# A change to a kernel

A Trainium2 kernel in Tile. Each change is traced through the code before it is run; then its result is given, and at the end why.

## The inputs

From the reference program:

~~~python
D_MODEL = 1024
BATCH = 1
SEQ = 1024
DEPTH = 2
DEC_BATCH = 1
DEC_SEQ = 64
PAST_LEN = 1024
CHUNK = 64
N_EVEN = (DEPTH + 1) // 2
N_ODD = DEPTH // 2
D_POOL = D_MODEL // 2
POOL_WINDOWS = (2, 4, 8, 16)
N_POOL_GROUPS = len(POOL_WINDOWS)
POOL_GROUP = D_POOL // N_POOL_GROUPS
POOL_STATE = max(POOL_WINDOWS) - 1
D_RNN = D_MODEL // 2
N_RNN_BLOCKS = 8
RNN_BLOCK = D_RNN // N_RNN_BLOCKS
CONV_WIDTH = 4
RG_C = 8.0
HEAD_DIM = 64
N_Q_HEADS = D_MODEL // HEAD_DIM
N_KV_HEADS = 4
GROUP = N_Q_HEADS // N_KV_HEADS
WINDOW = 128
N_MEM = 256
N_MEM_HEADS = 4
MEM_HEAD_DIM = D_MODEL // N_MEM_HEADS
D_FF = 4 * D_MODEL
EPS = 1e-6
NEG_INF = -1e30
kernel_name = 'hybrid_stream_pool_rglru_swa_step'
~~~

The reference program's inputs, by name, type and shape:

~~~text
x_prompt: float32 [1, 1024, 1024]
x_sample: float32 [1, 64, 1024]
state_pool: float32 [1, 1, 15, 512]
state_conv: float32 [1, 1, 3, 512]
state_lru: float32 [1, 1, 512]
cache_swa_k: float32 [1, 1, 128, 4, 64]
cache_swa_v: float32 [1, 1, 128, 4, 64]
cache_mem_k: float32 [2, 1, 256, 4, 256]
cache_mem_v: float32 [2, 1, 256, 4, 256]
mem_prompt: float32 [1, 256, 1024]
norm_mix: float32 [2, 1024]
norm_cross: float32 [2, 1024]
norm_mem: float32 [2, 1024]
norm_mlp: float32 [2, 1024]
norm_final: float32 [1024]
w_in_even: float32 [1, 1024, 1536]
conv_w: float32 [1, 4, 512]
conv_b: float32 [1, 512]
w_rg_a: float32 [1, 8, 64, 64]
b_rg_a: float32 [1, 512]
w_rg_x: float32 [1, 8, 64, 64]
b_rg_x: float32 [1, 512]
rg_lambda: float32 [1, 512]
pool_w: float32 [1, 4, 128, 128]
pool_scale: float32 [1, 512]
w_out_even: float32 [1, 1024, 1024]
w_qkv_odd: float32 [1, 1024, 1536]
attn_sinks: float32 [1, 16]
w_o_odd: float32 [1, 1024, 1024]
w_mq: float32 [2, 1024, 1024]
w_mk: float32 [2, 1024, 1024]
w_mv: float32 [2, 1024, 1024]
w_mo: float32 [2, 1024, 1024]
w_up: float32 [2, 1024, 4096]
w_down: float32 [2, 4096, 1024]
~~~

## The kernel

This version passes the check below. Parts that the changes do not touch are left out, as marked.

~~~python
from contextlib import ExitStack
import concourse.bass as bass
import concourse.tile as tile
from concourse import mybir
from concourse.masks import make_identity
F32 = mybir.dt.float32
F32R = mybir.dt.float32r
AF = mybir.ActivationFunctionType
OP = mybir.AluOpType
AX = mybir.AxisListType
D = 1024
KC = D // 128
NT1 = 512
NT2 = 576
T = NT1 + NT2
WIDTH = (NT1, NT2)
START = (0, NT1)
# ... lines 18 to 25 left out
def body(ctx, tc, I, O):
    nc = tc.nc
    act, dve, pool, pe = nc.scalar, nc.vector, nc.gpsimd, nc.tensor
    PSUM = bass.MemoryType.PSUM
    def dram(t, offset, ap):
        return bass.AP(tensor=t.tensor, offset=t.offset + offset, ap=ap)
    def f32(ap):
        return ap.bitcast(F32)
    const = ctx.enter_context(tc.tile_pool(name="const", bufs=1))
    xpool = ctx.enter_context(tc.tile_pool(name="xp", bufs=1))
    wst = ctx.enter_context(tc.tile_pool(name="wst", bufs=2))
    wpp = ctx.enter_context(tc.tile_pool(name="wpp", bufs=3))
# ... lines 38 to 45 stand in the diff
    def mm_bank():
        return bank(ps_mm, "mm")
    def s_bank():
        return bank(ps_s, "s")
    def t_bank():
        return bank(ps_t, "t")
    def cols(w, c0, n, k0=0, nk=KC):
        ncols = w.shape[-1]
        return [(slice(0, 128), None, dram(w, k0 * 128 * ncols + c0, [[ncols, 128], [128 * ncols, nk], [1, n]]))]
    def q_cols(w, p, g):
        ncols = w.shape[-1]
        return [(slice(0, 128), h, dram(w, (8 * p + 4 * h + g) * 64, [[ncols, 128], [128 * ncols, KC], [1, 64]]))
                for h in range(2)]
    def o_rows(w, n):
        ncols = w.shape[-1]
        out = []
        for h in range(2):
            for p in range(2):
                src = dram(w, (8 * p + 4 * h) * 64 * ncols + n * 128, [[ncols, 64], [64 * ncols, 4], [1, 128]])
                out.append((slice(64 * h, 64 * h + 64), p, src))
# ... lines 66 to 95 left out
        for pg in range(8):
# ... lines 97 to 101 left out
    class Weights:
        def __init__(self):
            self.loaded, self.split, self.used = 0, 0, 0
            self.stage, self.tiles = {}, {}
        def load(self):
            if self.loaded >= len(plan):
                return
            key, kind, pieces = plan[self.loaded]
            st = wst.tile([128, 1024], F32, tag="st", name="st")
            for rows, part, src in pieces:
                if kind == "n":
                    dst = st.rearrange("p (k n) -> p k n", n=128)
                elif kind == "d":
                    dst = st.rearrange("p (k n) -> p k n", n=256)
                elif kind == "q":
                    dst = st.rearrange("p (k h n) -> p k h n", h=2, n=64)[:, :, part]
                else:
                    dst = st.rearrange("p (q k n) -> p q k n", q=2, n=128)[rows, part]
# ... lines 120 to 122 left out
        def do_split(self):
# ... lines 124 to 126 left out
            wt = wpp.tile([128, 2, 1024], F32R, tag="wp", name="wp")
            act.activation(wt[:, 0], st, AF.Copy)
            dve.tensor_tensor(wt[:, 1], st, f32(wt[:, 0]), OP.subtract)
            self.tiles[self.split] = wt
            self.split += 1
        def ahead(self):
            while self.split < min(self.used + 2, len(plan)):
                while self.loaded < min(self.split + 2, len(plan)):
                    self.load()
                self.do_split()
            while self.loaded < min(self.split + 2, len(plan)):
                self.load()
        def get(self, key):
            assert plan[self.used][0] == key, (plan[self.used][0], key)
            if self.used not in self.tiles:
                self.ahead()
            wt = self.tiles.pop(self.used)
            self.used += 1
            n = 256 if plan[self.used - 1][1] == "d" else 128
            return wt.rearrange("p a (k n) -> p a k n", n=n)
    W = Weights()
    def product(ps, small, big):
        terms = small + big
        for i, (a, b) in enumerate(terms):
            pe.matmul(ps, a, b, start=i == 0, stop=i == len(terms) - 1)
    def dense(ps, wt, c0, nk, rhs):
        small, big = [], []
        for k in range(nk):
            h, l = rhs(k)
            wh, wl = wt[:, 0, k, c0:c0 + 128], wt[:, 1, k, c0:c0 + 128]
            small += [(wl, h), (wh, l)]
            big.append((wh, h))
        product(ps, small, big)
    def split(h, l, src, on_act=True):
        if on_act:
            act.activation(h, src, AF.Copy)
        else:
# ... lines 164 to 174 stand in the diff
        def rhs(self, c0, n):
            return lambda k: self.at(k, c0, n)
    ident = const.tile([128, 128], F32, name="ident")
    make_identity(nc, ident)
    ones = const.tile([128, 1], F32, name="ones")
    dve.memset(ones, 1.0)
    mhalf = const.tile([128, 8], F32, name="mhalf")
# ... lines 182 to 189 stand in the diff
            self.s, self.g = s, g
            self.n = WIDTH[s]
            self.pair = Pair() if pair else None
            self.out = None if pair else [hpp.tile([128, 4, NT2], F32, tag="hp", name="yT") for _ in range(2)]
            if pair:
                self.ss = nrm.tile([128, NT2], F32, tag="ss", name="ss", bufs=1)
            else:
                self.ss = hpp.tile([128, 4, NT2], F32, tag="hp", name="ssT")[:, 0]
        def chunk(self, c):
            xc, n = x[self.s][c], self.n
            g = gcol[:, c, self.g:self.g + 1]
            if self.pair is not None:
                h, l = self.pair.at(c, 0, n)
                act.activation(h, xc, AF.Copy, scale=g)
                dve.scalar_tensor_tensor(l, xc, g, f32(h), OP.mult, OP.subtract)
            else:
                act.activation(self.out[c // 4][:, c % 4, :n], xc, AF.Copy, scale=g)
# ... lines 207 to 225 left out
        def rows(self):
            n = self.n
            self.rb = nrm.tile([128, NT2], F32, tag="rb", name="rb", bufs=2)
            ps = t_bank()
            for b in range(4):
                pe.transpose(ps[:, 128 * b:128 * b + 128], self.rc[:, b:b + 1].to_broadcast([128, 128]), ident)
            act.activation(self.rb[:, :512], ps, AF.Copy)
            if n > 512:
                ps = t_bank()
                pe.transpose(ps[:, :64], self.rc[:64, 4:5].to_broadcast([64, 128]), ident[:64, :64])
                act.activation(self.rb[:, 512:n], ps[:, :64], AF.Copy)
    def load_vectors(p):
        v1 = p.tile([NCOL, D], F32, name="v1")
        for i, nm in ((G_MIX, "norm_mix"), (G_CROSS, "norm_cross"), (G_MEM, "norm_mem"), (G_MLP, "norm_mlp")):
            pool.dma_start(v1[i:i + 2], I[nm])
        pool.dma_start(v1[G_FIN:G_FIN + 1], I["norm_final"][None, :])
        v2 = p.tile([NV, 512], F32, name="v2")
        for i, ap in ((V_CONVW, I["conv_w"][0]), (V_CONVB, I["conv_b"]), (V_BA, I["b_rg_a"]), (V_BX, I["b_rg_x"]),
                      (V_LAM, I["rg_lambda"]), (V_PSC, I["pool_scale"]), (V_SCONV, I["state_conv"][0, 0]),
# ... lines 245 to 251 stand in the diff
            pe.transpose(ps[:, c * NCOL:(c + 1) * NCOL], v1[:, c * 128:(c + 1) * 128], ident[:NCOL, :NCOL])
        dve.tensor_copy(gcol.rearrange("p a b -> p (a b)"), ps[:, :KC * NCOL])
        ps = t_bank()
        for c in range(4):
            pe.transpose(ps[:, c * NV:(c + 1) * NV], v2[:, c * 128:(c + 1) * 128], ident[:NV, :NV])
        dve.tensor_copy(vcol.rearrange("p a b -> p (a b)"), ps[:, :4 * NV])
    def load_x(s):
        xp = I["x_prompt"][0]
        xs = I["x_sample"][0]
        nat = []
        for b in range(4):
            if b % 2 == 0:
                t = hpp.tile([128, 4, NT2], F32, tag="hp", name="xn").rearrange("p a b -> p (a b)")
            nat.append(t[:, b % 2 * D:b % 2 * D + D])
            pool.dma_start(nat[b], xp[START[s] + 128 * b:START[s] + 128 * b + 128, :])
        if s:
            t = hpp.tile([128, 4, NT2], F32, tag="hp", name="xn").rearrange("p a b -> p (a b)")
            nat.append(t[:, :D])
            pool.dma_start(nat[4][:64], xs)
# ... lines 271 to 282 left out
    def memory_kv(p):
        mn = p.tile([128, 2, D], F32, tag="kv", name="memn", bufs=2)
# ... lines 285 to 301 left out
        for l in range(2):
# ... lines 303 to 308 left out
            for j in range(4):
                kv = p.tile([128, 2, 2, 2, 256], F32R, tag="kv", name="kv", bufs=2)
                for which, wname, oname in ((0, "w_mk", "mem_k_p"), (1, "w_mv", "mem_v_p")):
                    nat = p.tile([128, 2, 256], F32, tag="mnat", name="mnat", bufs=2)
# ... lines 313 to 332 left out
                kv = p.tile([128, 2, 2, 2, 256], F32R, tag="kv", name="kv", bufs=2)
# ... lines 334 to 348 left out
    class Mixer:
        def __init__(self, p, queue):
            self.p, self.queue, self.owner = p, queue, {}
            self.y, self.jobs, self.open = [None, None], [[], []], [True, False]
            pwH = p.tile([128, 4, 128], F32R, name="pwH")
            pwL = p.tile([128, 4, 128], F32R, name="pwL")
            st = p.tile([128, 4, 128], F32, tag="gst", name="gst", bufs=1)
            pool.dma_start(st, I["pool_w"][0].rearrange("g c e -> c g e"))
            split(pwH, pwL, st)
            self.pw = (pwH, pwL)
            self.gw = []
            for gi, nm in enumerate(("w_rg_a", "w_rg_x")):
                gH = p.tile([128, 4, 128], F32R, name=f"gwH{gi}")
                gL = p.tile([128, 4, 128], F32R, name=f"gwL{gi}")
                st = p.tile([128, 4, 128], F32, tag="gst", name="gst", bufs=1)
                dve.memset(st, 0.0)
                wv = I[nm][0].rearrange("(c h) i j -> h i c j", h=2)
                for h in range(2):
                    pool.dma_start(st[64 * h:64 * h + 64, :, 64 * h:64 * h + 64], wv[h])
                split(gH, gL, st)
                self.gw.append((gH, gL))
            self.inv = p.tile([128, 16], F32, name="inv")
            pool.iota(self.inv, pattern=[[1, 16]], base=1, channel_multiplier=0, allow_small_or_imprecise_dtypes=True)
            self.invc = p.tile([128, 4, 16], F32, name="invc")
            for g in range(4):
                dve.tensor_scalar(self.invc[:, g], self.inv, float(2 << g), None, op0=OP.min)
            dve.reciprocal(self.invc, self.invc)
            self.decay()
            self.tail_x = p.tile([128, 4, 3], F32, name="tail_x")
            self.tail_p = p.tile([128, 4, 15], F32, name="tail_p")
            self.tail_h = p.tile([128, 4], F32, name="tail_h")
            self.state = p.tile([128, 2, 4, 19], F32, name="state")
# ... lines 381 to 529 left out
        def pool_chunk(self, s, g, U):
# ... lines 531 to 542 left out
            for k in range(g + 1):
# ... lines 544 to 546 left out
                cur, lo = nxt, lo + st
# ... lines 548 to 551 left out
            win = 2 << g
            for o, n, q in self.pieces(s):
                at = o + 15 * (q + 1)
# ... lines 555 to 577 left out
        def states(self):
            p = self.p
            for q, suffix in ((0, "p"), (1, "s")):
# ... lines 581 to 584 left out
                act.activation(o, ps[:19], AF.Copy)
                pool.dma_start(O["pool_" + suffix][0, 0], o[0:15])
                pool.dma_start(O["conv_" + suffix][0, 0], o[15:18])
                pool.dma_start(O["lru_" + suffix][0], o[18:19])
    class Job:
        done = False
    class Queue:
        def __init__(self):
            self.jobs = []
        def add(self, job):
            self.jobs.append(job)
        def step(self, n=1):
            for _ in range(n):
                for job in list(self.jobs):
                    said = next(job.gen, "end")
                    if said == "end":
                        job.done = True
                        self.jobs.remove(job)
                    if said is None:
                        break
        def drain(self):
            while self.jobs:
                self.step()
    def project_back(s, key, pair, after=None, queue=None):
        for n in range(8):
            wt = W.get((key, n))
            for b0, bn in BLOCKS[s]:
                ps = mm_bank()
                dense(ps[:, :bn], wt, 0, KC, pair.rhs(b0, bn))
                xs = x[s][n][:, b0:b0 + bn]
                dve.tensor_tensor(xs, xs, ps[:, :bn], OP.add)
            W.ahead()
            if queue is not None:
                queue.step(2)
            if after is not None:
                after(n)
    def cross(l, s, norm, p):
        n = WIDTH[s]
        o = None
        kvt, st = {}, {}
        def load_kv(j, which, q):
            if j < 4 and q <= s:
                tag = "kv"[which] + str(q)
                t = p.tile([128, 2, 2, 256], F32R, tag=tag, name=tag, bufs=1 if tag == "v1" else 2)
                pool.dma_start(t, kvd[l, q, j][:, which])
                kvt[j, which, q] = t
        def query(j):
            qh = p.tile([128, 2, NT2], F32R, tag="qh", name="qh", bufs=1)
            ql = p.tile([128, 2, NT2], F32R, tag="ql", name="ql", bufs=1)
            for c in range(2):
                wt = W.get((("mq", l, s), 2 * j + c))
                pss = []
                for b0, bn in BLOCKS[s]:
                    ps = mm_bank()
                    dense(ps[:, :bn], wt, 0, KC, norm.pair.rhs(b0, bn))
                    pss.append((b0, bn, ps))
                if j == 0 and c == 0:
                    norm.columns()
                    norm.rows()
                W.ahead()
                for b0, bn, ps in pss:
                    q32 = p.tile([128, 512], F32, tag="q32", name="q32", bufs=2)
# ... lines 647 to 653 left out
        def scores(j):
            qh, ql = st["q", j]
            ps_of = []
            for q, bl in groups:
                kv = kvt[j, 0, q]
                ps = s_bank()
                for i, (t0, m) in enumerate(bl):
                    small, big = [], []
                    for c in range(2):
                        a, b = qh[:, c, t0:t0 + m], ql[:, c, t0:t0 + m]
                        small += [(b, kv[:, 0, c]), (a, kv[:, 1, c])]
                        big.append((a, kv[:, 0, c]))
                    product(ps[:m, i * 256:(i + 1) * 256], small, big)
                m, k = bl[0][1], len(bl)
                sv = ps.rearrange("p (i m) -> p i m", m=256)
                mx = p.tile([128, 2], F32, tag="mx", name="mx", bufs=3)
                sm = p.tile([128, 2], F32, tag="sm", name="sm", bufs=3)
                pr = p.tile([128, 2, 256], F32, tag="pr", name="pr", bufs=3)
                dve.tensor_reduce(mx[:m, :k], sv[:m, :k], axis=AX.X, op=OP.max, negate=True)
                for i in range(k):
                    act.activation(pr[:m, i], sv[:m, i], AF.Exp, bias=mx[:m, i:i + 1], accum_out=sm[:m, i:i + 1])
                dve.reciprocal(sm[:m, :k], sm[:m, :k])
                for i in range(k):
                    dve.tensor_scalar(pr[:m, i], pr[:m, i], sm[:m, i:i + 1], None, op0=OP.mult)
                ps_of.append(pr)
            st["p", j] = ps_of
        def flip(j):
            prs = st.pop(("p", j))
            th = p.tile([128, 2, NT2], F32R, tag="th", name="th", bufs=1)
            tl = p.tile([128, 2, NT2], F32R, tag="tl", name="tl", bufs=1)
            for m in range(2):
                pt = t_bank()
                for b in range(4):
                    pe.transpose(pt[:, b * 128:(b + 1) * 128], prs[b // 2][:, b % 2, m * 128:(m + 1) * 128], ident)
                split(th[:, m, :512], tl[:, m, :512], pt)
            if s:
                pt = t_bank()
                for m in range(2):
                    pe.transpose(pt[:, m * 64:(m + 1) * 64], prs[2][:64, 0, m * 128:(m + 1) * 128], ident[:64, :64])
                split(th[:, :, 512:], tl[:, :, 512:], pt[:, :128].rearrange("p (m t) -> p m t", m=2))
            st["t", j] = (th, tl)
        def values(j):
            nonlocal o
            if o is None:
                o = Pair()
            th, tl = st.pop(("t", j))
            for c in range(2):
                for q in range(1 + s):
                    t0, m = ((0, 512), (512, 64))[q]
                    kv = kvt[j, 1, q]
                    ps = mm_bank()
                    small, big = [], []
                    for k in range(2):
                        vh, vl = (kv[:, i, k, c * 128:(c + 1) * 128] for i in range(2))
                        a, b = th[:, k, t0:t0 + m], tl[:, k, t0:t0 + m]
                        small += [(vl, a), (vh, b)]
                        big.append((vh, a))
                    product(ps[:, :m], small, big)
                    oh, ol = o.at(2 * j + c, t0, m)
                    split(oh, ol, ps[:, :m])
        for which, q in ((0, 0), (0, 1), (1, 0), (1, 1)):
# ... lines 715 to 729 left out
    def mlp(l, norms, after, p):
        blocks = [(0, 0, 512), (1, 0, 288), (1, 288, 288)]
        for g in range(8):
            us = [p.tile([128, 2, T], F32R, tag="u", name="u", bufs=4) for _ in range(4)]
            wts = {}
            def unit(f, bi):
                s, b0, bn = blocks[bi]
                nm = norms[s]
# ... lines 738 to 746 left out
                at = START[s] + b0
# ... lines 748 to 756 left out
            for m in range(4):
                wt = W.get((("down", l, g), m))
                for i in range(2):
                    c = 2 * m + i
                    for s, b0, bn in blocks:
                        at = START[s] + b0
                        ps = mm_bank()
                        dense(ps[:, :bn], wt, i * 128, 4, lambda k: (us[k][:, 0, at:at + bn], us[k][:, 1, at:at + bn]))
                        xs = x[s][c][:, b0:b0 + bn]
                        dve.tensor_tensor(xs, xs, ps[:, :bn], OP.add)
                    if g == 7:
                        after(c)
                W.ahead()
    class Window:
# ... lines 771 to 801 stand in the diff
                for b0, bn in BLOCKS[s]:
                    ps = mm_bank()
                    dense(ps[:, :bn], wt, 0, KC, norm.pair.rhs(b0, bn))
                    pss.append((b0, bn, ps))
                if i == 0:
                    norm.columns()
# ... lines 808 to 948 stand in the diff
            norm.chunk(c)
        return norm
    def phase(name):
        return tc.tile_pool(name=name, bufs=1, reuse_waits="tile")
    def store_y(norm, p):
        s = norm.s
        norm.columns()
        for b in range(4 + s):
            m = 128 if b < 4 else 64
            y = p.tile([128, D], F32, tag="ysb", name="ysb", bufs=2)
            for h in range(2):
                pt = s_bank()
                for c in range(4):
                    pe.transpose(pt[:m, c * 128:(c + 1) * 128], norm.out[h][:, c, b * 128:b * 128 + m], ident)
                if h == 0:
                    act.activation(y[:m, :512], pt[:m], AF.Copy, scale=norm.rc[:m, b:b + 1])
                else:
                    dve.tensor_scalar(y[:m, 512:], pt[:m], norm.rc[:m, b:b + 1], None, op0=OP.mult)
            dst = O["y_sample"][0] if b == 4 else O["y_prompt"][0, START[s] + 128 * b:START[s] + 128 * b + 128]
            nc.sync.dma_start(dst, y[:m])
    def main():
# ... lines 970 to 973 left out
        with phase("memory") as p:
            todo = [g for s in range(2) for g in (load_x(s),)]
            for i, _ in enumerate(memory_kv(p)):
                for _ in range(5):
                    if todo and next(todo[0], "end") == "end":
                        todo.pop(0)
            assert not todo
        norm = prepared(0, G_MIX)
        with phase("mixer") as p:
            q = Queue()
            mx = Mixer(p, q)
            for _ in mx.project(0, norm):
                q.step(5)
            norm = prepared(1, G_MIX)
            second = mx.project(1, norm)
            for _ in range(2):
                next(second)
                q.step(5)
            while any(not job.done for job in mx.jobs[0]):
                q.step()
            project_back(0, ("out", 0), mx.y[0], None, q)
            mx.open[1] = True
            for _ in second:
                q.step(5)
            c1 = prepared(0, G_CROSS)
            q.drain()
            project_back(1, ("out", 1), mx.y[1])
            mx.states()
        for l in range(2):
            if l == 1:
                with phase("window") as p:
# ... lines 1005 to 1015 stand in the diff
                cross(l, 0, c1, p)
                cross(l, 1, prepared(1, G_CROSS + l), p)
            with phase(f"mlp{l}") as p:
                norms = [None, None]
                def after(c):
                    for s in range(1 + l):
                        if c == 0:
                            norms[s] = Norm(s, G_FIN, pair=False) if l else Norm(s, G_MIX + 1)
                        norms[s].chunk(c)
                mlp(l, [prepared(s, G_MLP + l) for s in range(2)], after, p)
        with phase("end") as p:
# ... lines 1027 to 1029 left out
_INS = ['x_prompt', 'x_sample', 'state_pool', 'state_conv', 'state_lru', 'cache_swa_k', 'cache_swa_v', 'cache_mem_k',
        'cache_mem_v', 'mem_prompt', 'norm_mix', 'norm_cross', 'norm_mem', 'norm_mlp', 'norm_final', 'w_in_even',
        'conv_w', 'conv_b', 'w_rg_a', 'b_rg_a', 'w_rg_x', 'b_rg_x', 'rg_lambda', 'pool_w', 'pool_scale', 'w_out_even',
        'w_qkv_odd', 'attn_sinks', 'w_o_odd', 'w_mq', 'w_mk', 'w_mv', 'w_mo', 'w_up', 'w_down']
_OUTS = [('y_prompt', (1, 1024, 1024)), ('y_sample', (1, 64, 1024)), ('pool_p', (1, 1, 15, 512)),
         ('conv_p', (1, 1, 3, 512)), ('lru_p', (1, 1, 512)), ('swa_k_p', (1, 1, 128, 4, 64)),
         ('swa_v_p', (1, 1, 128, 4, 64)), ('mem_k_p', (2, 1, 256, 4, 256)), ('mem_v_p', (2, 1, 256, 4, 256)),
# ... lines 1037 to 1054 left out
~~~

## The check

Each version is built for the chip and then run in the instruction-level simulator with its race detector on. The run must end, and the outputs must be finite and agree with the reference within bounds. A version can fail by a data race, a semaphore race, a deadlock, NaN or inf, wrong values, a read of memory that it has not written, or a refusal by the build. The simulator fills memory that was never written with NaN and refuses most reads of bytes that still belong to an earlier tile. Tile gives a tile its slot at its first write; tiles of one tag take their slots in the order in which the code first writes them, while other ready work may be reordered; a deadlock over slots is found when the kernel is built.

## Change 1, to the kernel above

~~~diff
--- before.py
+++ after.py
@@ -38,8 +38,8 @@
     hpp = ctx.enter_context(tc.tile_pool(name="hpp", bufs=8))
     nrm = ctx.enter_context(tc.tile_pool(name="nrm", bufs=1))
     scr = ctx.enter_context(tc.tile_pool(name="scr", bufs=1, space=bass.MemoryType.DRAM))
-    ps_mm = ctx.enter_context(tc.tile_pool(name="ps_mm", bufs=3, space=PSUM))
-    ps_s = ctx.enter_context(tc.tile_pool(name="ps_s", bufs=3, space=PSUM))
+    ps_mm = ctx.enter_context(tc.tile_pool(name="ps_mm", bufs=2, space=PSUM))
+    ps_s = ctx.enter_context(tc.tile_pool(name="ps_s", bufs=4, space=PSUM))
     ps_t = ctx.enter_context(tc.tile_pool(name="ps_t", bufs=2, space=PSUM))
     def bank(p, tag):
         return p.tile([128, 512], F32, tag=tag, name=tag)
@@ -164,11 +164,14 @@
             dve.tensor_copy(h, src)
         dve.tensor_tensor(l, src, f32(h), OP.subtract)
     class Pair:
-        def __init__(self):
+        def __init__(self, whole=True):
             self.h, self.l = [], []
-            for i in range(2):
-                self.h.append(hpp.tile([128, 4, NT2], F32R, tag="hp", name="hpH"))
-                self.l.append(hpp.tile([128, 4, NT2], F32R, tag="hp", name="hpL"))
+            if whole:
+                self.more()
+                self.more()
+        def more(self):
+            self.h.append(hpp.tile([128, 4, NT2], F32R, tag="hp", name="hpH"))
+            self.l.append(hpp.tile([128, 4, NT2], F32R, tag="hp", name="hpL"))
         def at(self, c, c0=0, n=None, rows=slice(0, 128)):
             n = NT2 - c0 if n is None else n
             return (self.h[c // 4][rows, c % 4, c0:c0 + n], self.l[c // 4][rows, c % 4, c0:c0 + n])
@@ -182,8 +185,8 @@
     dve.memset(mhalf, -0.5)
     gcol = const.tile([128, KC, NCOL], F32, name="gcol")
     vcol = const.tile([128, 4, NV], F32, name="vcol")
-    sink = const.tile([128, 8], F32, name="sink")
-    nsink = const.tile([128, 8], F32, name="nsink")
+    sink = const.tile([128, 2, 8], F32, name="sink")
+    nsink = const.tile([128, 2, 8], F32, name="nsink")
     x = [[xpool.tile([128, WIDTH[s]], F32, name=f"x{s}_{c}") for c in range(KC)] for s in range(2)]
     class Norm:
         def __init__(self, s, g, pair=True):
@@ -245,7 +248,9 @@
                       (V_SLRU, I["state_lru"][0]), (V_SPOOL, I["state_pool"][0, 0])):
             pool.dma_start(v2[i:i + ap.shape[0]], ap)
         for h in range(2):
-            pool.dma_start(sink[64 * h:64 * h + 64], dram(I["attn_sinks"], h, [[0, 64], [2, 8]]))
+            pool.dma_start(sink[64 * h:64 * h + 64, 0], dram(I["attn_sinks"], h, [[0, 64], [2, 8]]))
+        for c in range(4):
+            dve.tensor_copy(sink[:, 1, 2 * c:2 * c + 2], sink[:, 0, 2 * (c ^ 1):2 * (c ^ 1) + 2])
         dve.tensor_scalar(nsink, sink, -1.0, None, op0=OP.mult)
         ps = t_bank()
         for c in range(KC):
@@ -771,31 +776,47 @@
         def __init__(self, p):
             self.p = p
             self.k = [[p.tile([128, T], F32R, name=f"k{i}_{a}") for i in range(2)] for a in range(2)]
-            self.v = {}
-            self.vs = p.tile([64, 2, 256], F32R, name="vs")
+            self.vz = [p.tile([128, 2, 2, 192], F32R, name=f"vz{b}") for b in range(8)]
+            for t in self.vz:
+                dve.memset(f32(t[:, :, :, 64:128]), 0.0)
+            self.bd = [p.tile([128, 2, 128], F32R, name=f"bd{b}") for b in range(2)]
+            for t in self.bd:
+                dve.memset(f32(t), 0.0)
             self.ck = [p.tile([128, 2, 128], F32R, name=f"ck{a}") for a in range(2)]
-            self.cv = p.tile([128, 2, 256], F32R, name="cv")
+        def block(self, b):
+            return self.vz[b % 6 if b < 9 else b - 3]
+        def put(self, b, src, rows=slice(0, 128), which=slice(0, 2)):
+            at = slice(0, 3, 2) if which == slice(0, 2) else slice(2 * which.start, 2 * which.start + 1)
+            h, l = (self.block(b)[rows, part].rearrange("p i (a d) -> p i a d", d=64)[:, :, at] for part in range(2))
+            split(h, l, src[rows, :, which])
         def caches(self):
             p = self.p
             ck, cv = I["cache_swa_k"][0, 0], I["cache_swa_v"][0, 0]
             pool.dma_start(O["swa_k_s"][0, 0, 0:64], ck[64:128])
             pool.dma_start(O["swa_v_s"][0, 0, 0:64], cv[64:128])
-            kn = p.tile([128, 256], F32, tag="nat", name="nat", bufs=2)
+            kn = p.tile([128, 256], F32, tag="nat", name="nat", bufs=1)
             pool.dma_start(kn, ck.rearrange("m k d -> m (k d)"))
-            vn = p.tile([128, 256], F32, tag="nat", name="nat", bufs=2)
-            pool.dma_start(vn, cv.rearrange("m k d -> m (k d)"))
+            vm = cv.rearrange("m k d -> m (k d)")
+            vn = p.tile([128, 256], F32, tag="nat", name="nat", bufs=1)
+            pool.dma_start(vn, vm)
+            v4 = vn.rearrange("p (i a d) -> p i a d", i=2, a=2)
+            self.put(9, v4, which=slice(0, 1))
+            vn = p.tile([128, 256], F32, tag="nat", name="nat", bufs=1)
+            pool.dma_start(vn[0:64], vm[64:128])
+            pool.dma_start(vn[64:128], vm[0:64])
+            v4 = vn.rearrange("p (i a d) -> p i a d", i=2, a=2)
+            self.put(10, v4, slice(0, 64), slice(1, 2))
+            self.put(9, v4, slice(64, 128), slice(1, 2))
             pt = t_bank()
             for i in range(2):
                 pe.transpose(pt[:, i * 128:(i + 1) * 128], kn[:, i * 128:(i + 1) * 128], ident)
             split(self.ck[0].rearrange("p a b -> p (a b)"), self.ck[1].rearrange("p a b -> p (a b)"), pt[:, :256])
-            split(self.cv[:, 0], self.cv[:, 1], vn)
         def project(self, s, norm):
             p = self.p
             n = WIDTH[s]
             t0 = START[s]
             rb = None
             vt = []
-            kout = None
             for i in range(4):
                 wt = W.get((("kv", s), 8 + i))
                 pss = []
@@ -808,141 +829,212 @@
                     norm.rows()
                     rb = norm.rb
                 W.ahead()
-                r = p.tile([128, NT2], F32, tag="kv32", name="kv32", bufs=2)
+                wide = p.tile([128, 64 + NT2], F32, tag="r", name="kv32", bufs=2)
+                r = wide[:, 64:]
                 for b0, bn, ps in pss:
                     dve.tensor_tensor(r[:, b0:b0 + bn], ps[:, :bn], rb[:, b0:b0 + bn], OP.mult)
                 if i < 2:
                     split(self.k[i][0][:, t0:t0 + n], self.k[i][1][:, t0:t0 + n], r[:, :n])
+                else:
+                    dve.memset(wide[:, :64], 0.0)
+                    vt.append(wide)
+                if s:
+                    if i % 2 == 0:
+                        out = t_bank()
+                    pe.transpose(out[:, i % 2 * 128:i % 2 * 128 + 128], r[:, 384:512], ident)
+                    pe.transpose(out[:64, 256 + i % 2 * 128:384 + i % 2 * 128], r[:, 512:576], ident)
+                    if i % 2:
+                        self.store(out, ("swa_k", "swa_v")[i // 2])
+            for b in range(5):
+                pt = t_bank()
+                last = b == 4
+                ma = 128 if not last else 64 * s
+                mb = 128 if not last or s else 64
+                for i in range(2):
+                    c0 = 128 * b + 64
+                    if ma:
+                        pe.transpose(pt[:ma, 256 * i:256 * i + 128], vt[i][:, c0:c0 + ma], ident)
+                    pe.transpose(pt[:mb, 256 * i + 128:256 * i + 256], vt[i][:, c0 - 64:c0 - 64 + mb], ident)
+                src = pt.rearrange("p (i a d) -> p i a d", i=2, a=4)[:, :, 0:4:3]
+                if last:
+                    self.put(4 * s + 4, src, slice(0, 64), slice(1, 2))
                     if s:
-                        if i == 0:
-                            kout = t_bank()
-                        pe.transpose(kout[:, i * 128:(i + 1) * 128], r[:, 384:512], ident)
-                        pe.transpose(kout[:64, 256 + i * 128:256 + (i + 1) * 128], r[:, 512:576], ident)
-                        if i == 1:
-                            self.store(kout, "swa_k")
+                        self.put(10, src, slice(0, 64), slice(0, 1))
+                        self.put(10, src, slice(64, 128), slice(1, 2))
+                elif b == 0 and s:
+                    self.put(4, src, which=slice(0, 1))
+                    self.put(4, src, slice(64, 128), slice(1, 2))
                 else:
-                    vt.append(r)
-            blocks = [(4 * s + b, 128 * b, 128) for b in range(4)] + ([(8, 512, 64)] if s else [])
-            for b, c0, m in blocks:
-                pt = t_bank()
-                for i in range(2):
-                    pe.transpose(pt[:m, i * 128:(i + 1) * 128], vt[i][:, c0:c0 + m], ident)
-                if b < 8:
-                    v = p.tile([128, 2, 256], F32R, tag="v", name="v", bufs=5)
-                    self.v[b] = v
-                else:
-                    v = self.vs
-                split(v[:m, 0], v[:m, 1], pt[:m, :256])
-                if b >= 7:
-                    nat = p.tile([128, 256], F32, tag="nat", name="nat", bufs=2)
-                    act.activation(nat[:m], pt[:m, :256], AF.Copy)
-                    dst = O["swa_v_p"][0, 0] if b == 7 else O["swa_v_s"][0, 0, 64:128]
-                    pool.dma_start(dst.rearrange("m k d -> m (k d)"), nat[:m])
+                    self.put(4 * s + b, src)
             self.q = Pair()
+            self.start(s)
             for pg in range(8):
                 wt = W.get((("q", s), pg))
                 for b0, bn in (((0, 512),), ((0, 320), (320, 256)))[s]:
                     ps = mm_bank()
                     dense(ps[:, :bn], wt, 0, KC, norm.pair.rhs(b0, bn))
-                    q32 = p.tile([128, 512], F32, tag="q32", name="q32", bufs=2)
+                    q32 = p.tile([128, 512], F32, tag="q32", name="q32", bufs=1)
                     dve.scalar_tensor_tensor(q32[:, :bn], ps[:, :bn], 0.125, rb[:, b0:b0 + bn], OP.mult, OP.mult)
                     h, lo = (self.queries(a, pg // 4)[:, b0 // 64:(b0 + bn) // 64, pg % 4] for a in (self.q.h, self.q.l))
                     split(h, lo, q32[:, :bn].rearrange("p (n t) -> p n t", t=64))
                 W.ahead()
+                if pg in (5, 6):
+                    self.step(pg - 5)
         def store(self, ps, nm):
             p = self.p
-            nat = p.tile([128, 256], F32, tag="nat", name="nat", bufs=2)
+            nat = p.tile([128, 256], F32, tag="nat", name="nat", bufs=1)
             act.activation(nat, ps[:, :256], AF.Copy)
             pool.dma_start(O[nm + "_p"][0, 0].rearrange("m k d -> m (k d)"), nat)
-            nat = p.tile([128, 256], F32, tag="nat", name="nat", bufs=2)
+            nat = p.tile([128, 256], F32, tag="nat", name="nat", bufs=1)
             act.activation(nat[:64], ps[:64, 256:512], AF.Copy)
             pool.dma_start(O[nm + "_s"][0, 0, 64:128].rearrange("m k d -> m (k d)"), nat[:64])
         def queries(self, tiles, i):
             return tiles[i].rearrange("p a b -> p (a b)").rearrange("p (n g t) -> p n g t", g=4, t=64)
-        def keys(self, n, i):
-            k = self.k[i]
+        def turns(self, n):
+            return (0, 1) if n % 2 == 0 else (1, 0)
+        def valid(self, n):
+            return ((128, 192), (0, 64)) if n == 0 else ((64, 192), (64, 192)) if n == 1 else ((0, 192), (0, 192))
+        def value_blocks(self, n):
             if n == 16:
-                return [(0, 128, self.ck[0][:, i], self.ck[1][:, i]),
-                        (128, 64, k[0][:, 1024:1088], k[1][:, 1024:1088])]
-            lo, hi = max(0, 64 * (n - 2)), 64 * n + 64
-            return [(0, hi - lo, k[0][:, lo:hi], k[1][:, lo:hi])]
-        def parts(self, n):
-            if n == 16:
-                return [(0, 128, self.cv, 0), (128, 64, self.vs, 0)]
+                return 9, 10, 10, 9
             if n == 0:
-                return [(0, 64, self.v[0], 0)]
-            if n == 1:
-                return [(0, 128, self.v[0], 0)]
-            if n % 2:
-                return [(64, 128, self.v[n // 2], 0), (0, 64, self.v[n // 2 - 1], 64)]
-            return [(0, 128, self.v[n // 2 - 1], 0), (128, 64, self.v[n // 2], 0)]
-        def scores(self, n, kv):
-            p = self.p
-            i, rows = kv // 2, slice(64 * (kv % 2), 64 * (kv % 2) + 64)
-            q0 = 64 * n - START[n // 8] if n < 16 else 512
-            nk = 64 * min(n + 1, 3)
-            ps = s_bank()
-            sv = ps[:, :384].rearrange("p (g m) -> p g m", g=2)
+                return None, None, 0, 0
+            return n // 2 - 1 + n % 2, n // 2, n // 2 + n % 2, n // 2 - 1 if n > 1 else None
+        def scores(self, j):
+            n, i = j["n"], j["i"]
+            blk = n - 8 * (n >= 8)
+            j["s"] = [s_bank()[:, :384].rearrange("p (g m) -> p g m", g=2) for _ in range(2)]
+            for sv, a, (lo, hi) in zip(j["s"], self.turns(n), self.valid(n)):
+                rows = slice(64 * a, 64 * a + 64)
+                if n == 16:
+                    keys = [(0, 128, *(t[rows, i] for t in self.ck)), (128, 64, *(t[rows, 1024:] for t in self.k[i]))]
+                else:
+                    k0 = max(0, 64 * n - 128)
+                    keys = [(lo, hi - lo, *(t[rows, k0:k0 + hi - lo] for t in self.k[i]))]
+                for gp in range(2):
+                    qh, ql = (self.queries(t, i)[rows, blk, 2 * gp:2 * gp + 2] for t in (self.q.h, self.q.l))
+                    for c0, m, kh, kl in keys:
+                        product(sv[:, gp, c0:c0 + m], [(ql, kh), (qh, kl)], [(qh, kh)])
+        def maxima(self, j):
+            n, i, p = j["n"], j["i"], self.p
+            mx, es = (p.tile([128, 4], F32, tag=nm, name=nm, bufs=3) for nm in ("mx", "es"))
+            cs = slice(4 * i, 4 * i + 4)
+            for f, (lo, hi) in enumerate(self.valid(n)):
+                dve.tensor_reduce(mx[:, 2 * f:2 * f + 2], j["s"][f][:, :, lo:hi], axis=AX.X, op=OP.max, negate=True)
+            dve.tensor_tensor(mx, mx, nsink[:, n % 2, cs], OP.min)
+            dve.tensor_tensor(es, mx, sink[:, n % 2, cs], OP.add)
+            j["mx"], j["es"] = mx, es
+        def exponentials(self, j):
+            n, p = j["n"], self.p
+            pr = p.tile([128, 2, 384], F32, tag="pr", name="pr", bufs=2)
+            sm = p.tile([128, 4], F32, tag="sm", name="sm", bufs=3)
+            for f, (lo, hi) in enumerate(self.valid(n)):
+                if n == 1:
+                    act.activation(pr[:, :, 192 * f:192 * f + 64], j["s"][f][:, :, lo:lo + 64], AF.Copy, scale=0.0)
+                for gp in range(2):
+                    c = 2 * f + gp
+                    act.activation(pr[:, gp, 192 * f + lo:192 * f + hi], j["s"][f][:, gp, lo:hi], AF.Exp,
+                                   bias=j["mx"][:, c:c + 1], accum_out=sm[:, c:c + 1])
+            act.activation(j["es"], j["es"], AF.Exp)
+            j["pr"], j["sm"] = pr, sm
+        def factors(self, j):
+            dve.tensor_tensor(j["sm"], j["sm"], j["es"], OP.add)
+            dve.reciprocal(j["sm"], j["sm"])
+        def normalise(self, j):
+            for f, (lo, hi) in enumerate(self.valid(j["n"])):
+                part = j["pr"][:, :, 192 * f + lo:192 * f + hi]
+                by = j["sm"][:, 2 * f:2 * f + 2].unsqueeze(2).to_broadcast([128, 2, hi - lo])
+                pool.tensor_tensor(part, part, by, OP.mult)
+        def flip(self, j):
+            n, pr = j["n"], j["pr"]
+            if n:
+                j["big"] = t_bank()
+                for f in range(2):
+                    for gp in range(2):
+                        c0 = 256 * f + 128 * gp
+                        pe.transpose(j["big"][:, c0:c0 + 128], pr[:, gp, 256 * f:256 * f + 128], ident)
+            j["small"] = mm_bank()
             for gp in range(2):
-                qh, ql = (self.queries(a, i)[rows, q0 // 64, 2 * gp:2 * gp + 2] for a in (self.q.h, self.q.l))
-                for c0, m, kh, kl in self.keys(n, i):
-                    product(sv[:, gp, c0:c0 + m], [(ql, kh[rows]), (qh, kl[rows])], [(qh, kh[rows])])
-            mx = p.tile([128, 2], F32, tag="mx", name="mx", bufs=4)
-            sm = p.tile([128, 2], F32, tag="sm", name="sm", bufs=4)
-            es = p.tile([128, 2], F32, tag="es", name="es", bufs=4)
-            pr = p.tile([128, 2, 192], F32, tag="pr", name="pr", bufs=4)
-            cs = slice(2 * kv, 2 * kv + 2)
-            dve.tensor_reduce(mx, sv[:, :, :nk], axis=AX.X, op=OP.max, negate=True)
-            dve.tensor_tensor(mx, mx, nsink[:, cs], OP.min)
-            dve.tensor_tensor(es, mx, sink[:, cs], OP.add)
-            for gp in range(2):
-                act.activation(pr[:, gp, :nk], sv[:, gp, :nk], AF.Exp, bias=mx[:, gp:gp + 1],
-                               accum_out=sm[:, gp:gp + 1])
-            act.activation(es, es, AF.Exp)
-            dve.tensor_tensor(sm, sm, es, OP.add)
-            dve.reciprocal(sm, sm)
-            for gp in range(2):
-                dve.tensor_scalar(pr[:, gp, :nk], pr[:, gp, :nk], sm[:, gp:gp + 1], None, op0=OP.mult)
-            return pr
-        def flip(self, n, pr):
-            p = self.p
-            pt = t_bank()
-            out = []
-            for c0, m, v, r0 in self.parts(n):
-                big = m == 128
-                at = 0 if big else 256
-                for gp in range(2):
-                    pe.transpose(pt[:m, at + gp * 128:at + (gp + 1) * 128], pr[:, gp, c0:c0 + m], ident)
-                nm = "tb" if big else "ts"
-                th = p.tile([128, 2, 256], F32R, tag=nm, name=nm, bufs=2)
-                split(th[r0:r0 + m, 0], th[r0:r0 + m, 1], pt[:m, at:at + 256])
-                out.append((th[r0:r0 + m, 0], th[r0:r0 + m, 1], v[r0:r0 + m, 0], v[r0:r0 + m, 1]))
-            return out
-        def values(self, n, kv, parts):
-            i, rows = kv // 2, slice(64 * (kv % 2), 64 * (kv % 2) + 64)
-            q0 = 64 * n - START[n // 8] if n < 16 else 512
-            ps = mm_bank()
-            small, big = [], []
-            for th, tl, vh, vl in parts:
-                cs = slice(128 * i, 128 * i + 128)
-                small += [(vl[:, cs], th), (vh[:, cs], tl)]
-                big.append((vh[:, cs], th))
-            product(ps[:, :256], small, big)
-            oh = self.o.h[i][rows, :, q0:q0 + 64]
-            ol = self.o.l[i][rows, :, q0:q0 + 64]
-            split(oh, ol, ps[rows, :256].rearrange("p (g t) -> p g t", g=4))
-        def attend(self, s):
-            self.o = Pair()
-            todo = [(n, kv) for n in (list(range(8)) if s == 0 else list(range(8, 17))) for kv in range(4)]
-            LAG1, LAG2 = 2, 3
-            pr, fl = {}, {}
-            for t in range(len(todo) + LAG2):
-                if t < len(todo):
-                    pr[t] = self.scores(*todo[t])
-                if 0 <= t - LAG1 < len(todo):
-                    fl[t - LAG1] = self.flip(todo[t - LAG1][0], pr.pop(t - LAG1))
-                if 0 <= t - LAG2 < len(todo):
-                    self.values(*todo[t - LAG2], fl.pop(t - LAG2))
+                pe.transpose(j["small"][:, 128 * gp:128 * gp + 128], pr[:, gp, 128:256], ident)
+        def spread(self, j):
+            n, i = j["n"], j["i"]
+            t = hpp.tile([128, 4, NT2], F32R, tag="hp", name="probs").rearrange("p a b -> p (a b)")
+            th, tl = t[:, :768], t[:, 768:1536]
+            j["th"], j["tl"] = th, tl
+            act.activation(th[:, 512:768], j["small"][:, :256], AF.Copy)
+            if n:
+                act.activation(th[:, :512], j["big"], AF.Copy)
+            blocks = self.value_blocks(n)
+            for f, a in enumerate(self.turns(n)):
+                if blocks[2 + f] is not None:
+                    rows = slice(64 * f, 64 * f + 64)
+                    src = self.block(blocks[2 + f])[rows, :, i, 128 * a:128 * a + 64]
+                    dst = self.bd[n % 2][rows, :, 64 * a:64 * a + 64]
+                    if f:
+                        dve.tensor_copy(dst, src)
+                    else:
+                        act.activation(dst, src, AF.Copy)
+        def rest(self, j):
+            dve.tensor_tensor(j["tl"][:, 512:768], j["small"][:, :256], f32(j["th"][:, 512:768]), OP.subtract)
+            if j["n"]:
+                dve.tensor_tensor(j["tl"][:, :512], j["big"], f32(j["th"][:, :512]), OP.subtract)
+        def values(self, j):
+            n, i, th, tl = j["n"], j["i"], j["th"], j["tl"]
+            blocks = self.value_blocks(n)
+            few, most = [], []
+            def add(vh, vl, ts):
+                few.extend([(vl, th[:, ts]), (vh, tl[:, ts])])
+                most.append((vh, th[:, ts]))
+            bd = self.bd[n % 2]
+            add(bd[:, 0], bd[:, 1], slice(512, 768))
+            for f, a in enumerate(self.turns(n)):
+                if n:
+                    v, cs = self.block(blocks[f]), slice(64 * a, 64 * a + 128)
+                    add(v[:, 0, i, cs], v[:, 1, i, cs], slice(256 * f, 256 * f + 256))
+            j["o"] = mm_bank()
+            product(j["o"][:, :256], few, most)
+        def result(self, j, part):
+            n, i = j["n"], j["i"]
+            c0 = 64 * (n - 8 * (n >= 8))
+            if len(self.o.h) <= i:
+                self.o.more()
+            h, l = (t[i][:, :, c0:c0 + 64] for t in (self.o.h, self.o.l))
+            src = j["o"][:, :256].rearrange("p (g t) -> p g t", g=4)
+            if part == 0:
+                act.activation(h, src, AF.Copy)
+            else:
+                dve.tensor_tensor(l, src, f32(h), OP.subtract)
+        def start(self, s):
+            chunks = list(range(8)) if s == 0 else list(range(8, 17))
+            self.jobs = [dict(n=n, i=i) for i in range(2) for n in chunks]
+            self.o = Pair(False)
+        def step(self, t):
+            def at(k):
+                return [self.jobs[t - k]] if 0 <= t - k < len(self.jobs) else []
+            for j in at(2):
+                self.flip(j)
+            for j in at(0):
+                self.scores(j)
+            for j in at(3):
+                self.values(j)
+            for j in at(1):
+                self.factors(j)
+                self.normalise(j)
+            for j in at(2):
+                self.spread(j)
+            for j in at(4):
+                self.result(j, 0)
+            for j in at(0):
+                self.maxima(j)
+                self.exponentials(j)
+            for j in at(2):
+                self.rest(j)
+            for j in at(4):
+                self.result(j, 1)
+        def attend(self):
+            with tc.manual_schedule():
+                for t in range(2, len(self.jobs) + 4):
+                    self.step(t)
     def prepared(s, g):
         norm = Norm(s, g)
         for c in range(KC):
@@ -1005,11 +1097,11 @@
                     win = Window(p)
                     win.caches()
                     win.project(0, norms[0])
-                    win.attend(0)
+                    win.attend()
                     norm = prepared(1, G_MIX + 1)
                     project_back(0, ("wo", 0), win.o)
                     win.project(1, norm)
-                    win.attend(1)
+                    win.attend()
                     c1 = prepared(0, G_CROSS + 1)
                     project_back(1, ("wo", 1), win.o)
             with phase(f"cross{l}") as p:
~~~

### Trace

1. Hunks in order.
 - `ps_mm` goes from 3 to 2 buffers, `ps_s` from 3 to 4; `ps_t` stays at 2 (8 banks).
 - `Pair` gains `whole` and `more()`, tag `hp`.
 - `sink`/`nsink` become `[128, 2, 8]`, with a swapped copy at index 1.
 - `Window` gets `vz` (8 value tiles), `bd` (2 tiles), and `block`/`put`.
 - `caches` fills blocks 9 and 10.
 - `project` gets `wide` (tag `r`, a 64-column pad), new value transposes, and steps 0 and 1 of attention.
 - Attention becomes a pipeline (`scores`, `maxima`, `exponentials`, `factors`, `normalise`, `flip`, `spread`, `rest`, `values`, `result`) run under `tc.manual_schedule()`.
 - `main` drops the argument of `attend`.

2. Sinks. The DMA puts head `2j+h` in column j, half h. Job i uses `slice(4*i, 4*i+4)`, which is column 4i+2a+gp. For odd n, `turns` swaps a, and `2 * (c ^ 1)` swaps the pairs of columns. The DMAs write index 0 and the four copies write index 1 before `nsink` reads both. Closed.

3. Value blocks. Which keys does block b hold? For a=0 it holds 128b..128b+127; for a=1, 128b-64..128b+63.
 - n=0: `None, None, 0, 0`. `bd` rows 0-63 take a=0 keys 0..63; rows 64-127 take a=1 of block 0, also keys 0..63. `valid` puts probabilities in 128..191 and 192..255, exactly the columns that `small` transposes.
 - n=1: blocks 0, 0, 1, None. Unused columns are zeroed by `AF.Copy, scale=0.0` from scores already written, and `bd[1]` rows 64-127 hold zeros or old finite values.
 - n=8: blocks 3, 4, 4, 3. Slot 3 is not overwritten in s=1, whose blocks 4..8 take slots 4, 5, 0, 1, 2. Block 4, a=1, rows 0-63 come from `self.put(4 * s + 4, ...)` in s=0; s=1 writes its rows 64-127.
 - n=16: 9, 10, 10, 9. a=0 of block 9 is cache 0..127. a=1 of block 10 is cache 64..127 followed by the new 64 keys.
 Every range read has a writer, and columns 64:128 are zeroed at construction. Values close.

4. Transposes in `project`. b=0 reads wide[64:192] and wide[0:128], the pad zeroed by `dve.memset(wide[:, :64], 0.0)`. b=4, s=0 reads wide[512:576], the last 64 prompt columns of the half. b=4, s=1 reads wide[576:640] and wide[512:640], within 640. `[:, :, 0:4:3]` picks the unshifted a=0 and the shifted a=1. Closed.

5. Engines. `pool.tensor_tensor` in `normalise` touches only SBUF (`pr`, `sm`). DVE subtractions take one PSUM input each. The two score turns use different row halves but different banks, so the PSUM page's warning about different row tiles writing one bank is met. `memset` through `f32()` writes zeros into an F32R tile; the printed lines do not show whether a producer check objects. Open, but weak.

6. `hp`, 8 slots. q takes 4. Steps 0 and 1 use none while the norm pair holds its 4. From step 2, `probs` of job t-2 needs the slot of job t-4, whose `values` ran in step t-1. `o` takes 2 for i=0 and 2 more when i=1 reaches `result`, after q's first two tiles have had their last `scores`. Two slots remain for `probs`. `pr` with 2 buffers also fits, since `flip` of t-2 precedes `exponentials` of t. Closed.

7. `ps_mm` now has 2 slots. In step t the code runs `flip(t-2)`, writing `small`; `scores(t)`; `values(t-3)`, writing `o`; then `spread(t-2)`, `result(t-4, 0)`, `rest(t-2)` and `result(t-4, 1)`. What is live when `j["o"] = mm_bank()` of job t-3 is first written?
 - t=2: small of job 0 only, read out in the same step.
 - t=3: small of job 1, then o of job 0. Two.
 - t=4: o of job 0 is still unread, since its `result` is later in this step. small of job 2 takes the other slot. o of job 1 is a third.
 So from t=4, `values` must wait for a bank read only by code printed after it in the same step.

8. Is that wait itself a cycle? If `tc.manual_schedule()` fixes one global order, the slot can never be freed and the build stops at t=4. If it fixes only each engine's order, ACT and DVE may run ahead: `result(0)` needs `values(0)`, already done, and `spread(2)` needs `flip(2)`, ahead of `values(1)` on PE. `bd[n % 2]` alternates, so `spread(2)` (n=2) writes `bd[0]` while `values(1)` (n=1) reads `bd[1]`. Under that reading, t=4 only stalls.

9. Does the parity alternate everywhere? For s=0, n runs 0..7 then 0..7, so job 7 is odd and job 8 even. For s=1 the chunks are 8..16, nine of them: job 8 is n=16, i=0, and job 9 is n=8, i=1. Both use `bd[0]`. Step t=11 of s=1:
 - PE: `flip(9)` writes small of 9. `values(8)` needs a bank, while the two are held by o of 7 and small of 9.
 - ACT: `spread(9)` copies th, then `act.activation(dst, src, AF.Copy)` into `bd[0]` rows 0-63. That must follow the `bd[0]` read in `values(8)`. `result(7, 0)`, the ACT read of o of 7, is queued behind it.
 - DVE: `dve.tensor_copy(dst, src)` into `bd[0]` rows 64-127 also waits for `values(8)`. `rest(9)`, which releases small of 9, and `result(7, 1)`, which releases o of 7, are both behind it.
 `values(8)` waits for either release, and both stand behind copies that wait for `values(8)`. With each engine's order held by `tc.manual_schedule()`, no later instruction passes the blocked copy. The cycle is closed even with only per-engine order held.

10. Other banks. `s` takes 2 per job, read in the same step, out of 4. `big` takes one of two `t` banks. Elsewhere, `query` and the kv loop hold two `mm` banks at s=1 while `norm.columns()` runs; its bank is in left-out lines, so nothing is concluded there.

11. Weighing. Numbers, sinks, blocks and `hp` slots hold on the printed lines. The `mm` slots do not: three are live in issue order from t=4, and in s=1 at t=11 the two copies into `bd[0]` complete a cycle independent of how slots are timed. Tile settles slots at build, so the forecast is a deadlock reported there, before any simulated value. The F32R `memset` is the lesser possibility of a refusal.

Verdict before the run: it deadlocks (chance of passing: 8 in 100).

### Result

The version deadlocked.

~~~text
DeadlockException: Deadlock detected!
Tile wp_16808 (needed by I-16809, InstActivation from kernel.py::128) is waiting for a slot of tag 'wp' (without tag= or offset=, a tile's tag is its name) of pool 'wpp' (bufs=3); all of that tag's slots are held by wp_15531, wp_15628, wp_16748.
Tile st_16811 (needed by I-16812, InstDMACopy from kernel.py::120) is waiting for a slot of tag 'st' (without tag= or offset=, a tile's tag is its name) of pool 'wst' (bufs=2); all of that tag's slots are held by st_15631, st_16751.
Tile mm_16182 (needed by I-16183, InstMatmult from kernel.py::151) is waiting for a slot of tag 'mm' (without tag= or offset=, a tile's tag is its name) of pool 'ps_mm' (bufs=2); all of that tag's slots are held by mm_16124, mm_16165.
If the tiles on a line above must be live at the same time, raise bufs= for their tag or give some of them another tag.
  line 1143, in kernel: with tile.TileContext(nc) as tc, ExitStack() as ctx:
~~~

## Trying a fix

Step 9 found it. In s=1 at t=11, mm_16124 is job 7's `o`, mm_16165 job 9's `small`, and mm_16182 the `o` wanted by `values(8)`. Moving both `result` calls before `spread` frees job 7's bank without needing another `bd` tile; the wp and st waits follow.

~~~diff
--- before.py
+++ after.py
@@ -1021,8 +1021,9 @@
                 self.factors(j)
                 self.normalise(j)
+            for j in at(4):
+                self.result(j, 0)
+                self.result(j, 1)
             for j in at(2):
                 self.spread(j)
-            for j in at(4):
-                self.result(j, 0)
             for j in at(0):
                 self.maxima(j)
@@ -1030,6 +1031,4 @@
             for j in at(2):
                 self.rest(j)
-            for j in at(4):
-                self.result(j, 1)
         def attend(self):
             with tc.manual_schedule():
~~~

At t=11 both reads of job 7's bank now precede the `bd[0]` copies on ACT and DVE; they need only `values(7)`. The bank frees, `values(8)` runs, and the copies follow. Output tiles now take `hp` slots before the new `probs`: at t=4 four q, two probs and two output tiles make eight; at t=13 two q, four output and two probs again make eight. A fault hidden behind the deadlock, such as a race or a refused memset, remains the main risk. Chance of passing: 85 in 100.

The patched version passed the check.

The run confirms that the patch lets the build finish and the check pass with `bufs=2`; the patched version was not run on a chip. The patch cures the cycle; `values(8)` still waits for a bank, but the reads that free it no longer wait for `values(8)`. It gives up issuing `spread` ahead of `result`, and placing `maxima`, `exponentials` and `rest` between `result`'s ACT copy and its DVE subtraction. The forecast's "they need only `values(7)`" is short: `result(7, 1)` also reads `f32(h)`, written by `result(7, 0)`. The code shows no second place to mend.

## Why change 1 failed

When no other slot of its tag can come free, an instruction that releases a slot must not stand, on its in-order engine, behind one that waits for the instruction needing that slot. This follows from the code's order, the `bufs=2` of the message and the per-engine order that `tc.manual_schedule()` holds.

Before the change there was no `bd` tile, and `values` read its bank out by `split` in the same call, with three `mm` slots.

On a chip. The build stops while the instructions are being ordered, so no program exists and nothing reaches a chip.

The trace in hindsight. Step 9 decided it, and its job and time are those of the stop. The result settles step 8: the build got past t=4 of both halves, so per-engine order held there and the third bank only had to be waited for. The F32R `memset` of step 5 is not refused, since the patched version keeps it. Step 10's doubt about `query` and the kv loop, which rested on left-out lines, is answered too: the patched version builds with `bufs=2`. Step 6's `hp` count holds in the patched order as well. What step 5 says of `normalise` on Pool is supported by the pass as far as the check goes.

To carry over. When a software pipeline alternates a tile by an index's parity, list the real job order across every seam, here n=16 followed by n=8. At each repeat, check whether the overwrite stands ahead, on its engine, of the release that its reader needs.
